# A change to a kernel

A Trainium2 kernel in raw Bass. Each change is traced through the code before it is run; then its result is given, and at the end why.

## The inputs

From the reference program:

~~~python
D_MODEL = 1024
BATCH = 1
SEQ = 256
DEPTH = 1
DEC_BATCH = 8
DEC_SEQ = 4
PAST_LEN = 2048
PAGE_SIZE = 128
D_MIX = D_MODEL
D_RET = D_MIX // 2
D_MOBA = D_MIX - D_RET
RET_HEADS = 4
RET_DK = D_RET // RET_HEADS
RET_DV = D_RET // RET_HEADS
RET_CHUNK = 128
MOBA_HEADS = 8
MOBA_HD = D_MOBA // MOBA_HEADS
MOBA_BLOCK = 256
MOBA_TOPK = 3
MOBA_Q_BLOCK = 64
N_EXPERTS = 32
TOP_K = 4
D_FF = D_MODEL
SWIGLU_LIMIT = 7.0
SWIGLU_ALPHA = 1.702
ROPE_BASE = 10000.0
EPS = 1e-5
D_IN = 4 * D_RET + 3 * D_MOBA
SPLIT_POINTS = (D_RET, 2 * D_RET, 3 * D_RET, 4 * D_RET, 4 * D_RET + D_MOBA, 4 * D_RET + 2 * D_MOBA)
NEG = -1e30
kernel_name = 'hymba_retention_moba_moe_step'
_drawn_inputs = setup_inputs
def setup_inputs(seed: int = 0) -> dict:
    key = jax.random.key(seed)
    ks = jax.random.split(key, 18)
    f32 = jnp.float32
    n_pages = PAST_LEN // PAGE_SIZE
    n_used = DEC_BATCH * n_pages
    n_phys = n_used + n_used // 4
    def nrm(k, shape, s):
        return jax.random.normal(k, shape, f32) * s
    return {
        'x_prompt': nrm(ks[0], (BATCH, SEQ, D_MODEL), 1.0),
        'x_sample': nrm(ks[1], (DEC_BATCH, DEC_SEQ, D_MODEL), 1.0),
        'cache_k': nrm(ks[2], (DEPTH, n_phys, PAGE_SIZE, MOBA_HEADS, MOBA_HD), 1.0),
        'cache_v': nrm(ks[3], (DEPTH, n_phys, PAGE_SIZE, MOBA_HEADS, MOBA_HD), 1.0),
        'state_ret': nrm(ks[4], (DEPTH, DEC_BATCH, RET_HEADS, RET_DK, RET_DV), 0.3),
        'page_table': jax.random.permutation(ks[5], n_phys)[:n_used].reshape(DEC_BATCH, n_pages).astype(jnp.int32),
        'norm1_g': 1.0 + nrm(ks[6], (DEPTH, D_MODEL), 0.02),
        'w_in': nrm(ks[7], (DEPTH, D_MODEL, D_IN), D_MODEL ** -0.5),
        'ret_norm_g': 1.0 + nrm(ks[8], (DEPTH, D_RET), 0.02),
        'w_out': nrm(ks[9], (DEPTH, D_MIX, D_MODEL), D_MIX ** -0.5),
        'norm2_g': 1.0 + nrm(ks[10], (DEPTH, D_MODEL), 0.02),
        'router_w': nrm(ks[11], (DEPTH, D_MODEL, N_EXPERTS), D_MODEL ** -0.5),
        'router_b': nrm(ks[12], (DEPTH, N_EXPERTS), 0.01),
        'w_gate_up': nrm(ks[13], (DEPTH, N_EXPERTS, D_MODEL, 2 * D_FF), D_MODEL ** -0.5),
        'b_gate_up': nrm(ks[14], (DEPTH, N_EXPERTS, 2 * D_FF), 0.01),
        'w_down': nrm(ks[15], (DEPTH, N_EXPERTS, D_FF, D_MODEL), D_FF ** -0.5),
        'b_down': nrm(ks[16], (DEPTH, N_EXPERTS, D_MODEL), 0.01),
        'final_norm_g': 1.0 + nrm(ks[17], (D_MODEL,), 0.02),
    }
def setup_inputs(seed=0):
    import zlib
    import numpy as np
    out = dict(_drawn_inputs(seed))
    spreads = {}
    factors = {'b_gate_up': 8.0, 'b_down': 8.0, 'final_norm_g': 2.853}
    for name, (base, spread) in spreads.items():
        noise = np.random.default_rng([zlib.crc32(name.encode()), seed]).standard_normal(out[name].shape)
        drawn = base * np.exp(spread * noise) if base else spread * noise
        out[name] = __import__('jax').numpy.asarray(drawn.astype(out[name].dtype))
    for name, factor in factors.items():
        out[name] = (out[name] * factor).astype(out[name].dtype)
    return out
~~~

## The kernel

This version passes the check below. Parts that the changes do not touch are left out, as marked.

~~~python
from contextlib import ExitStack
import numpy as np
import concourse.bass as bass
from concourse import mybir
F32 = mybir.dt.float32
I32 = mybir.dt.int32
U32 = mybir.dt.uint32
ALU = mybir.AluOpType
ACT = mybir.ActivationFunctionType
AXX = mybir.AxisListType.X
P = 128
D = 1024
KC = D // P
LP = 256
NS = 32
SEQS = 8
PAGES = 16
TILES = 3
TOK = LP + NS
COLS = (P, P, NS)
E = 32
F2 = 2048
SLOTS = 64
PAIRS = E // 2
ROUNDS = -(-TOK // SLOTS)
# ... lines 26 to 29 left out
RH = 4
MH = 8
SCALE = 64 ** -0.5
# ... lines 33 to 38 left out
GAMMA = [1.0 - 2.0 ** (-5 - h) for h in range(RH)]
def shape_constants():
    parts = []
    def put(name, a):
        full = np.zeros((P, a.shape[1]), np.float32)
        full[: a.shape[0]] = a
# ... lines 45 to 50 stand in the diff
    ang = [(p.astype(np.float32)[:, None] * inv[None]).astype(np.float32) for p in pos]
    for name, f in (("cos", np.cos), ("sin", np.sin)):
        t = np.zeros((P, TILES * half), np.float32)
# ... lines 54 to 73 left out
    put("k_dec", kd)
    put("causal", np.where(n[None, :] <= n[:, None], 0.0, NEG))
# ... lines 76 to 82 stand in the diff
    valid = np.ones((P, TILES))
    valid[NS:, 2] = 0.0
    put("before8", np.tile(np.tril(np.ones((8, 8)), -1).reshape(1, 64), (P, 1)))
    put("valid", valid)
    first_late = sum(a.shape[1] for _, a in parts)
    put("iota", np.tile(np.arange(ROUNDS * SLOTS, dtype=np.float32), (P, 1)))
    put("earlier", np.triu(np.ones((P, P)), 1))
    put("ones", np.ones((P, P)))
    table, at = {"late": (first_late, 0)}, 0
    for name, a in parts:
        table[name] = (at, a.shape[1])
        at += a.shape[1]
    return table, np.ascontiguousarray(np.concatenate([a for _, a in parts], 1))
class Ring:
    def __init__(self, banks, full, empty):
        self.banks, self.full, self.empty, self.n, self.base = banks, full, empty, 0, 0
    def bank(self):
        return self.banks[self.n % 2]
    def wait_empty(self, pe):
        if self.n >= 2:
            pe.wait_ge(self.empty, self.base + (self.n - 1))
    def filled(self, instruction):
        instruction.then_inc(self.full, 1)
        self.n += 1
        return self.n
    def wait_full(self, eng):
        eng.wait_ge(self.full, self.base + (self.n + 1))
    def emptied(self, instruction):
        instruction.then_inc(self.empty, 1)
        self.n += 1
        return self.n
    def loop(self, base):
        self.base = base
    def leave(self, passes, per_pass):
        self.base = 0
        self.n += (passes - 1) * per_pass
def build_kernel(nc, t, table, outs):
    with ExitStack() as ctx:
        def sem(name):
            return ctx.enter_context(nc.semaphore(name))
# ... lines 123 to 126 left out
        psum = ctx.enter_context(nc.psum_tensor("psum", [P, 8, 512], F32))
        def at(start, *dims):
            flat = arena[:, start:start + int(np.prod(dims))]
            if len(dims) == 1:
                return flat
            names = "abcd"[:len(dims)]
            return flat.rearrange(f"p ({' '.join(names)}) -> p {' '.join(names)}",
                                  **dict(zip(names, dims)))
        gu = at(0, KC, F2)
        win = at(0, 3, KC, 512)
# ... lines 137 to 143 stand in the diff
        rot_q = at(DN, TILES, RH, P)
        rot_k = at(DN + 1536, TILES, RH, P)
# ... lines 146 to 152 left out
        def const(name):
            a, n = table[name]
            return consts[:, a:a + n]
        ident = const("ident")
# ... lines 157 to 159 left out
        stat = at(cur, 64); cur += 64
        own_s = at(cur, 2, NS); cur += 2 * NS
        sm = at(cur, 2, 64); cur += 128
        pm = at(cur, 64); cur += 64
        page_sb = at(cur, SEQS * PAGES)[0:1].bitcast(I32); cur += SEQS * PAGES
# ... lines 165 to 170 stand in the diff
        z = at(Z, 3, TILES, 512)
        mv_s = at(cur, 512); cur += 512
        SR = cur; cur += 4096
        s_raw = at(SR, 2, PAGES * P)
# ... lines 175 to 183 stand in the diff
        out_s0, out_s1 = mv_s, pt_sb[:, 0, :]
        assert cur <= WORDS, cur
# ... lines 186 to 225 left out
        before = at(Q + 1114, 2, 64)
# ... lines 227 to 241 left out
        AHEAD = 2
# ... lines 243 to 247 left out
        x_s = t["x_sample"].rearrange("s i d -> (s i) d")
        w_in = t["w_in"][0].rearrange("(k p) e -> p k e", p=P)
# ... lines 250 to 258 stand in the diff
        consts_in, tables_in, gains_in, pages_in, router_in = map(sem, (
# ... lines 260 to 274 stand in the diff
        mvs_ready, mk_stored, mv_stored = map(sem, ("mvs_ready", "mk_stored", "mv_stored"))
        rot_done, kdec_ready, qdec_ready, vblk_ready = map(sem, (
            "rot_done", "kdec_ready", "qdec_ready", "vblk_ready"))
        state_new, state_stored, st2_ready = map(sem, ("state_new", "state_stored", "st2_ready"))
        sig_ready, var_ready, std_ready, ret_ready = map(sem, (
            "sig_ready", "var_ready", "std_ready", "ret_ready"))
        wo_full, y_zero, y_ready, y_std, y_rstd, hn_ready = map(sem, (
            "wo_full", "y_zero", "y_ready", "y_std", "y_rstd", "hn_ready"))
        lg_full, d4_ready, e4_ready, gates_ready, rank_full = map(sem, (
            "lg_full", "d4_ready", "e4_ready", "gates_ready", "rank_full"))
        gt_full, rank_ready, moe_zero = map(sem, ("gt_full", "rank_ready", "moe_zero"))
        over_ready, work_ready = sem("over_ready"), sem("work_ready")
        gu_in = [sem(f"gu_in{i}") for i in range(KC)]
        gu_odd_in = [sem(f"gu_odd_in{i}") for i in range(AHEAD)]
# ... lines 289 to 300 left out
        mark = {}
        block = ctx.enter_context(nc.Block())
        def wait_all(engine, marks):
            for semaphore, value in marks:
                engine.wait_ge(semaphore, value)
        def extra_pairs(engine):
            engine.wait_ge(over_ready, 1)
            return engine.value_load(n_over_i[0:1, 0:1], min_val=0, max_val=EXTRA)
        def load_pages(engine, seqs, done, cache, g, i, wait):
            pages = {}
            for s in seqs:
                row = page_sb[0:1, bass.ds(i * 4 + PAGES * (4 * g + s), 4)]
                pages[s] = nc.values_load_multi_w_load_instructions(
                    row, engines=[engine.engine], min_val=0, max_val=n_phys - 1)[1]
            for j in range(4):
                wait(j)
# ... lines 317 to 326 stand in the diff
            V = Ring((2, 3), d_full, d_empty)
            mm, tr = nc.tensor.matmul, nc.tensor.transpose
            def transposes(ring, blocks, rows=P):
                ring.wait_empty(pe)
                b = ring.bank()
                col = 0
                for src in blocks:
                    m = src.shape[1]
                    last = tr(psum[0:m, b, col:col + rows], src, ident[0:rows, 0:rows])
                    col += rows
                return ring.filled(last)
            def project(b, after_first=lambda: None):
                w = win[:, b % 3]
                pe.wait_ge(win_in[b % 3], 16 * (b // 3 + 1))
                lhs = h_t
                marks = []
                for tile, ring in ((0, A), (1, V)):
                    ring.wait_empty(pe)
                    for k in range(KC):
                        last = mm(psum[:, ring.bank(), :], lhs[:, k, tile * P:(tile + 1) * P],
                                  w[:, k, :], start=k == 0, stop=k == KC - 1)
                    marks.append((ring, ring.filled(last)))
                    if tile == 0:
                        after_first()
                ring = V if b % 2 else A
                ring.wait_empty(pe)
                for k in range(KC):
                    for j in range(4):
                        last = mm(psum[NS * j:NS * (j + 1), ring.bank(), 0:P],
                                  lhs[:, k, LP:TOK], w[:, k, j * P:(j + 1) * P],
                                  start=k == 0, stop=k == KC - 1)
                marks.append((ring, ring.filled(last)))
                mark[f"block{b}"] = (ring.full, ring.n)
                mark[f"z{b}"] = [(r.empty, n) for r, n in marks]
                return marks
            def evacuated(marks):
                for ring, n in marks:
                    pe.wait_ge(ring.empty, n)
            def z_transposes(slot, sample_ring, before=()):
                got = []
                for tile, ring in ((0, A), (1, V), (2, sample_ring)):
                    r = COLS[tile]
# ... lines 369 to 376 stand in the diff
            transposes(V, [gain_in[0:20, :]], 20)
            for tile in range(2):
                pe.wait_ge(x_in[tile], 16)
                for ring, k0 in ((A, 0), (V, 4)):
                    n = transposes(ring, [x_sb[:, tile, k * P:(k + 1) * P] for k in range(k0, k0 + 4)])
            pe.wait_ge(x_scaled, 1)
# ... lines 383 to 433 stand in the diff
                n = transposes(A, [s_raw[:, g, (4 * q + j) * P:(4 * q + j + 1) * P] for j in range(4)])
                mark[f"pt{v}"] = (a_full, n)
                return n
# ... lines 437 to 457 stand in the diff
            def o_transposes(g):
# ... lines 459 to 465 stand in the diff
                V.wait_empty(pe)
                heads = HEADS0[4 * u:4 * u + 4] if u < 2 else HEADS1[2 * (u - 2):2 * (u - 2) + 2]
# ... lines 468 to 478 left out
            pe.wait_ge(p_probs, 1)
            for u in range(6):
# ... lines 481 to 487 stand in the diff
                for c in range(2):
                    for u in range(2):
# ... lines 490 to 577 left out
            pe.wait_ge(d_empty, sc[2])
            pe.wait_ge(state_in, 16)
            sample_retention_output()
            def sample_state(h):
                pe.wait_ge(vblk_ready, h + 1)
                for half in range(2):
                    V.wait_empty(pe)
                    last = mm(psum[:, V.bank(), :], k_dec[0:NS, 2, h, :],
                              v_blk[0:NS, 4 * half:4 * half + 4, :], start=True, stop=True)
# ... lines 587 to 593 stand in the diff
            pt = p_transposes(6)
# ... lines 595 to 597 left out
            pe.wait_ge(a_empty, n_st1)
            retention_output(0)
            retention_output(1)
            pe.wait_ge(own_ready, 1)
            output_part(1, 0, 5, attention)
            sample_state(2)
            pe.wait_ge(o_norm, 1)
            pe.wait_ge(win_in[2], 16 * 3)
# ... lines 606 to 759 left out
        def _(act):
            A = Ring((0, 1), a_full, a_empty)
            chain = [0]
            def link(ins):
                chain[0] += 1
                ins.then_inc(act_step, 1)
                act.wait_ge(act_step, chain[0])
            def copy(out, in_, scale=1.0):
                return nc.scalar.activation(out, in_, ACT.Copy, scale=scale)
            def evacuate(out, rows=P, width=512):
                A.wait_full(act)
                A.emptied(copy(out, psum[0:rows, A.bank(), 0:width]))
            def evacuate_sample(out):
                A.wait_full(act)
                for j in range(4):
                    ins = copy(out[:, P * j:P * (j + 1)], psum[NS * j:NS * (j + 1), A.bank(), 0:P])
                A.emptied(ins)
# ... lines 777 to 782 left out
            def evacuate_t(dst, tile):
                w = COLS[tile]
                A.wait_full(act)
                A.emptied(copy(dst[:, 0:4, tile * P:tile * P + w],
                               psum[:, A.bank(), 0:4 * w].rearrange("p (c w) -> p c w", c=4)))
# ... lines 788 to 794 left out
            def square_root(tiles):
                nc.scalar.activation(stat[:, 3 + tiles.start:3 + tiles.stop], stat[:, tiles], ACT.Sqrt,
                                     scale=1.0 / D, bias=const("eps")).then_inc(x_rms, 1)
            square(2)
            square_root(slice(2, 3))
            act.wait_ge(x_rstd, 1)
            copy(x_sb[0:NS, 2, :], x_sb[0:NS, 2, :], scale=stat[0:NS, 8:9]).then_inc(x_scaled, 1)
            act.wait_ge(d_empty, 1)
# ... lines 803 to 806 left out
            square(1)
# ... lines 808 to 835 stand in the diff
                    s = s_raw[:, g, 256 * b:256 * (b + 1)]
                    ins = nc.scalar.activation(s, s, ACT.Exp, bias=sm[:, g, 24 + b:25 + b],
                                               scale=SCALE, accum_out=sm[:, g, 40 + b:41 + b])
                ins.then_inc(probs_ready, 1)
                nc.scalar.activation(own_s[:, g, :], own_s[:, g, :], ACT.Exp,
                                     bias=sm[:, g, 32:33], scale=SCALE,
                                     accum_out=sm[:, g, 48:49]).then_inc(own_probs, 1)
            def evacuate_pt(v):
                if v >= 2:
# ... lines 845 to 851 stand in the diff
                ins = nc.scalar.activation(s_prompt[:, b, :], s_prompt[:, b, :], ACT.Exp,
                                           bias=pm[:, 16 + b:17 + b], scale=SCALE,
                                           accum_out=pm[:, 32 + b:33 + b])
            for h in range(MH):
                s = s_prompt[:, 8 + 2 * h:10 + 2 * h, :]
                ins = nc.scalar.activation(s, s, ACT.Exp, bias=pm[:, 24 + h:25 + h], scale=SCALE,
                                           accum_out=pm[:, 40 + h:41 + h])
            ins.then_inc(p_exp, 1)
            evacuate_pt(1)
            act.wait_ge(mk_stored, 32)
# ... lines 862 to 961 left out
        def _(dve):
# ... lines 963 to 965 left out
            def link(ins):
                chain[0] += 1
                ins.then_inc(dve_step, 1)
                dve.wait_ge(dve_step, chain[0])
            def evacuate(out, rows=P, width=512):
                V.wait_full(dve)
                V.emptied(v.tensor_copy(out, psum[0:rows, V.bank(), 0:width]))
            def evacuate_sample(out):
                V.wait_full(dve)
                for j in range(4):
                    ins = v.tensor_copy(out[:, P * j:P * (j + 1)], psum[NS * j:NS * (j + 1), V.bank(), 0:P])
                V.emptied(ins)
            def evacuate_scaled(dst, w, tile, chunks, gains):
                V.wait_full(dve)
                for n, k in enumerate(chunks):
                    ins = v.tensor_scalar(dst[:, k, tile * P:tile * P + w],
# ... lines 982 to 984 left out
            def evacuate_t(dst, tile):
                w = COLS[tile]
                V.wait_full(dve)
# ... lines 988 to 993 stand in the diff
            evacuate_scaled(h_t, P, 0, range(4, 8), gain)
            evacuate_scaled(h_t, P, 1, range(4, 8), gain)
            dve.wait_ge(x_rms, 2)
            v.reciprocal(stat[:, 6:8], stat[:, 3:5]).then_inc(x_rstd, 1)
            dve.wait_ge(x_rstd, 2)
            dve.wait_ge(zeroed, 2)
            def evacuate_block(slot):
# ... lines 1001 to 1028 stand in the diff
                v.reduce_sum(gate, s, axis=AXX)
                link(v.reduce_max(peak, s, axis=AXX))
# ... lines 1031 to 1041 left out
                link(v.reduce_max(w[:, 35:36], own_s[:, g, :], axis=AXX))
                link(v.reduce_max(w[:, 33:34], w[:, 34:36], axis=AXX))
# ... lines 1044 to 1055 stand in the diff
                for c in range(4):
                    for u in range(2):
                        dst = mix_t[64 * u:64 * (u + 1), 4 + c, LP + 16 * g:LP + 16 * (g + 1)]
                        ins = v.tensor_copy(dst.rearrange("p (s i) -> p s i", s=4),
# ... lines 1060 to 1069 stand in the diff
                V.wait_full(dve)
                if u < 2:
                    ins = v.tensor_tensor(s_prompt[:, 4 * u:4 * u + 4, :],
                                          psum[:, V.bank(), :].rearrange("p (b t) -> p b t", b=4),
                                          causal.unsqueeze(1).broadcast_to([P, 4, P]), ALU.add)
                else:
                    h = 2 * (u - 2)
                    dst = s_prompt[:, 8 + 2 * h:12 + 2 * h, :].rearrange("p (h b) t -> p h b t", h=2)
                    src = psum[:, V.bank(), :].rearrange("p (h b t) -> p h b t", h=2, b=2)
# ... lines 1079 to 1082 left out
            dve.wait_ge(d_empty, n)
# ... lines 1084 to 1329 left out
            def final_norm(tile):
# ... lines 1331 to 1335 left out
                v.scalar_tensor_tensor(y_out[0:w, tile, :], y[0:w, tile, :], r[0:w], f_gain[0:w, :],
                                       ALU.mult, ALU.mult).then_inc(yo_ready, 1)
# ... lines 1338 to 1344 left out
        def _(pool):
            g_ = nc.gpsimd
            chain = [0]
            def link(ins):
                chain[0] += 1
                ins.then_inc(pool_step, 1)
# ... lines 1351 to 1382 stand in the diff
            wait_all(pool, mark["prompt_o"])
            t1, t2 = tmp[:, :, :, 0:64], tmp[:, :, :, 64:128]
            for slot, dst, waits in ((0, rot_q, mark["z3"]), (1, rot_k, mark["z4"])):
                wait_all(pool, waits)
                src = z[:, slot].rearrange("p t (h d) -> p t h d", h=RH)
# ... lines 1388 to 1395 left out
                pool.sem_inc(rot_done, 1)
# ... lines 1397 to 1419 left out
            pool.wait_ge(*mark["pt7"])
            link(g_.memset(y[:, 2, :], 0.0))
            pool.sem_inc(y_zero, 1)
            wait_all(pool, mark["ret_mix"])
# ... lines 1424 to 1427 left out
            pool.sem_inc(moe_zero, 1)
            pool.wait_ge(*mark["w_out"])
            g_.memset(rankm.rearrange("p a b -> p (a b)"), BIG)
            link(g_.memset(gates.rearrange("p a b -> p (a b)"), 0.0))
# ... lines 1432 to 1444 stand in the diff
                    sp.wait_ge(*mark[f"block{b - 3}"])
# ... lines 1446 to 1472 stand in the diff
                if v == 2:
                    load_block(7)
# ... lines 1475 to 1479 left out
            def load_gu(e, k, one=0):
                src = w_gu[e] if isinstance(e, int) else w_gu[bass.ds(e, 1)].rearrange("a d f -> (a d) f")
                src = src[P * k:P * (k + 1), :]
                if one and k < AHEAD:
                    sp.dma_start(gu_odd[k], src).then_inc(gu_odd_in[k], 16)
                else:
                    sp.dma_start(gu[:, k, :], src).then_inc(gu_in[k], 16)
# ... lines 1487 to 1576 left out
    outs = [nc.dram_tensor(f"out_{i}", shape, F32, kind="ExternalOutput").ap()
            for i, shape in enumerate(_OUTS)]
# ... lines 1579 to 1581 left out
~~~

## The check

Each version is built for the chip and then run in the instruction-level simulator with its race detector on. The run must end, and the outputs must be finite and agree with the reference within bounds. A version can fail by a data race, a semaphore race, a deadlock, NaN or inf, wrong values, a read of memory that it has not written, or a refusal by the build. The simulator fills memory that was never written with NaN and refuses most reads of bytes that still belong to an earlier tile. The race detector takes semaphore waits and drains, with what follows from them, as order. Queue order serves between TensorE's matmuls and transposes, except in the row-tile case below; on another engine it does not order a compute instruction's write after an earlier compute instruction's read, whatever the distance. It also counts as data races, when nothing orders them, two engines on one PSUM bank and 32-partition quadrant, reads included; two matmuls from different row tiles of one tiling mode into one bank and quadrant; and two Pool instructions in which different Q7 cores both read or both write the same 16 partitions, the cores being counted from each operand's start partition. A wait on an engine's compute instruction covers its earlier compute instructions. Most reads of SBUF or PSUM bytes last written under another tensor's name are refused, padding included.

## Change 1, to the kernel above

~~~diff
--- before.py
+++ after.py
@@ -45,6 +45,7 @@
         parts.append((name, full))
     put("ident", np.eye(P))
     put("eps", np.full((P, 1), EPS))
+    put("lane", (np.arange(P) % 32)[:, None])
     half = 64
     inv = (np.float32(10000.0) ** (-np.arange(half, dtype=np.float32) / half)).astype(np.float32)
     pos = [np.arange(P), P + np.arange(P), PAGES * P + np.arange(NS) % 4]
@@ -76,7 +77,7 @@
     own = np.full((P, 2, NS), NEG)
     for g in range(2):
         for r in range(P):
-            s, i = 4 * g + r // 32, r % 4
+            s, i = 4 * g + r % 4, r // 4 % 4
             own[r, g, 4 * s:4 * s + i + 1] = 0.0
     put("own_mask", own.reshape(P, -1))
     put("seq_mask", (seq[:, None] == np.arange(SEQS)[None]) * 1.0)
@@ -137,7 +138,7 @@
         state = at(12288, SEQS, RH, P)
         DN = 16384
         dn = at(DN, KC, D)
-        kt_sb = at(DN, 2, 4, 4, P)
+        kt_sb = at(DN, 2, 4 * 512)
         x_sb = at(DN + 4096, TILES, D)
         pt_prompt = at(DN, 24, P)
         s_prompt = at(DN + 4096, 24, P)
@@ -165,6 +166,7 @@
         cmp = at(cur, 2, 8, 8); cur += 128
         KV = cur; cur += 8192
         kv = at(KV, 4, 4, 512)
+        k_raw = at(KV, 4, 4 * 512)
         HT = cur; cur += 2304
         h_t = at(HT, KC, TOK)
         Z = cur; cur += 4608
@@ -175,9 +177,13 @@
         Q = cur; cur += 3328
         mq_t = at(Q, 4, TOK)
         mk_t = at(Q + 1152, 4, TOK)
-        q_blk = at(Q + 2304, SEQS, 4, NS)
+        qk = at(Q + 2304, 2, 16, NS)
         MX = cur; cur += 2304
         mix_t = at(MX, KC, TOK)
+        q_own = at(MX + D, 2, 4, NS)
+        pages_b = at(MX + D + 256, 2, PAGES).bitcast(I32)
+        k_rows = at(MX + D + 288, 2 * PAGES).bitcast(U32)
+        q_t32 = at(MX + D + 320, P)
         o_sb = (at(SR + 1024, 512), mv_s)
         pt_sb = at(cur, 2, 512); cur += 1024
         pt_own = at(DN + 7936, 2, P)
@@ -250,9 +256,9 @@
         w_out = t["w_out"][0].rearrange("(k p) e -> p k e", p=P)
         w_gu = t["w_gate_up"][0]
         w_dn = t["w_down"][0]
-        ck = t["cache_k"][0].rearrange("n p h d -> n p (h d)")
+        ck = t["cache_k"][0].rearrange("n (b r) h d -> (n b) (r h d)", r=4)
         cv = t["cache_v"][0].rearrange("n p h d -> n p (h d)")
-        n_phys = ck.shape[0]
+        n_phys = cv.shape[0]
         BLOCKS = [4, 5, 6, 0, 1, 2, 3]
         SLOT = [0, 1, 2, 0, 1, 2, 0]
         late_in, st2_stored = sem("late_in"), sem("st2_stored")
@@ -260,15 +266,19 @@
             "consts_in", "tables_in", "gains_in", "pages_in", "router_in"))
         x_in = [sem(f"x_in{i}") for i in range(TILES)]
         win_in = [sem(f"win_in{i}") for i in range(3)]
-        kv_in = [sem(f"kv_in{i}") for i in range(4)]
-        kv_pool_in = [sem(f"kv_pool_in{i}") for i in range(4)]
+        v_in = [sem(f"v_in{i}") for i in range(4)]
+        k_in = [sem(f"k_in{i}") for i in range(4)]
+        v_pages_in = sem("v_pages_in")
+        k_rows_ready, k_trans, k_scored = map(sem, ("k_rows_ready", "k_trans", "k_scored"))
+        qt_ready, qk_zero, qk_ready, q_own_ready, o_recip = map(sem, (
+            "qt_ready", "qk_zero", "qk_ready", "q_own_ready", "o_recip"))
         state_in, y_in, fg_in, bias_in = map(sem, ("state_in", "y_in", "fg_in", "bias_in"))
         a_full, a_empty, d_full, d_empty = map(sem, ("a_full", "a_empty", "d_full", "d_empty"))
         act_step, dve_step, pool_step = map(sem, ("act_step", "dve_step", "pool_step"))
         zeroed = sem("zeroed")
-        x_rms, x_rstd, x_scaled, qblk_ready = map(sem, ("x_rms", "x_rstd", "x_scaled", "qblk_ready"))
+        x_rms, x_rstd, x_scaled = map(sem, ("x_rms", "x_rstd", "x_scaled"))
         own_full, own_ready = sem("own_full"), sem("own_ready")
-        qk_done, s_evac = sem("qk_done"), sem("s_evac")
+        s_evac = sem("s_evac")
         soft_bias, probs_ready, own_probs = map(sem, ("soft_bias", "probs_ready", "own_probs"))
         v_used, o_norm = sem("v_used"), sem("o_norm")
         p_bias, p_exp, p_probs = map(sem, ("p_bias", "p_exp", "p_probs"))
@@ -317,10 +327,8 @@
                 for s in seqs:
                     engine.dma_start(kv[:, j, s, :], cache[bass.ds(pages[s][j], 1)].rearrange("a p n -> p (a n)"))\
                         .then_inc(done[j], 16)
-        SP_SEQS, POOL_SEQS = (0, 1, 2), (3,)
-        def k_pages(engine, seqs, done, g, i):
-            load_pages(engine, seqs, done, ck, g, i, lambda j: engine.wait_ge(
-                d_full, i * 8 + (mark["k_base"] + 32 * g + 2 * j - 6)))
+        K_UNITS = 2 * PAGES
+        UNITS_IN = (2, 4, 4, 4, 4, 5, 5, 4)
         @block.tensor
         def _(pe):
             A = Ring((0, 1), a_full, a_empty)
@@ -369,8 +377,6 @@
                     n = transposes(ring, [z[0:r, slot, tile, c * P:(c + 1) * P] for c in range(4)], r)
                     got.append((ring, n))
                 return got
-            pe.sem_inc(qk_done, 2)
-            pe.sem_inc(s_evac, 1)
             pe.sem_inc(u_read, 1)
             pe.wait_ge(consts_in, 16)
             pe.wait_ge(gains_in, 48)
@@ -383,51 +389,78 @@
             n_x = transposes(A, [x_sb[0:NS, 2, k * P:(k + 1) * P] for k in range(KC)], NS)
             pe.wait_ge(a_empty, n_x)
             pe.wait_ge(d_empty, V.n)
-            mq = project(0)
-            mk = project(1)
-            evacuated(mq)
-            mqt = z_transposes(0, A)
-            evacuated(mk)
-            mark["mq_t"] = [(r.empty, n) for r, n in mqt]
-            mkt = z_transposes(1, V)
-            mv = project(2)
-            pe.wait_ge(qblk_ready, 1)
-            evacuated(mkt)
+            def sample_part(b):
+                pe.wait_ge(win_in[b % 3], 16 * (b // 3 + 1))
+                w = win[:, b % 3]
+                A.wait_empty(pe)
+                for k in range(KC):
+                    for j in range(4):
+                        last = mm(psum[NS * j:NS * (j + 1), A.bank(), 0:P],
+                                  h_t[:, k, LP:TOK], w[:, k, j * P:(j + 1) * P],
+                                  start=k == 0, stop=k == KC - 1)
+                return A.filled(last)
+            def k_unit(u):
+                g, n = u // PAGES, u % PAGES
+                bank = (4, 6)[u // 4 % 2]
+                pe.wait_ge(k_trans, u + 1)
+                if u % 4 == 0 and u >= 8:
+                    pe.wait_ge(s_evac, u // 4 - 1)
+                kt = kt_sb[:, u % 2, :].rearrange("p (e t) -> p e t", e=16)
+                for x in range(4):
+                    for c in range(4):
+                        last = mm(psum[NS * c:NS * (c + 1), bank, P * (n % 4):P * (n % 4 + 1)],
+                                  qk[:, g, 4 * c + x, :], kt[:, 4 * c + x, :],
+                                  start=x == 0, stop=x == 3)
+                last.then_inc(k_scored, 1)
+            def prompt_part(b, tile, first, units):
+                pe.wait_ge(win_in[b % 3], 16 * (b // 3 + 1))
+                w = win[:, b % 3]
+                A.wait_empty(pe)
+                bank = A.bank()
+                for k in range(KC):
+                    last = mm(psum[:, bank, :], h_t[:, k, tile * P:(tile + 1) * P],
+                              w[:, k, :], start=k == 0, stop=k == KC - 1)
+                    if k == KC - 1:
+                        n = A.filled(last)
+                    if first == 0 and tile == 0 and b == 0 and k == 5:
+                        pe.wait_ge(qk_ready, 1)
+                    for u in range(first + units * k // KC, first + units * (k + 1) // KC):
+                        k_unit(u)
+                return n
+            def slot_transposes(slot):
+                return [transposes(A, [z[0:COLS[tile], slot, tile, c * P:(c + 1) * P] for c in range(4)],
+                                   COLS[tile]) for tile in range(TILES)]
+            q_bank = A.bank()
+            mark["q_sample"] = (a_full, sample_part(0), q_bank)
+            prompt_part(0, 0, 0, 2)
+            mq = prompt_part(0, 1, 2, 4)
+            mark["block0"] = (a_full, A.n)
+            prompt_part(1, 0, 6, 4)
+            prompt_part(1, 1, 10, 4)
+            mk = sample_part(1)
+            mark["block1"] = (a_full, A.n)
+            mark["z1"] = [(a_empty, mk)]
+            pe.wait_ge(a_empty, mq)
+            slot_transposes(0)
+            prompt_part(2, 0, 14, 4)
+            pe.wait_ge(a_empty, mk)
+            mkt = slot_transposes(1)
+            prompt_part(2, 1, 18, 5)
+            pe.wait_ge(q_own_ready, 1)
+            pe.wait_ge(a_empty, mkt[2])
             for g in range(2):
                 for c in range(4):
-                    for s in range(4):
-                        last = mm(psum[NS * s:NS * (s + 1), 5, NS * g:NS * (g + 1)],
-                                  q_blk[:, 4 * g + s, c, :], mk_t[:, c, LP:TOK],
-                                  start=c == 0, stop=c == 3)
+                    last = mm(psum[NS * c:NS * (c + 1), 5, NS * g:NS * (g + 1)],
+                              q_own[:, g, c, :], mk_t[:, c, LP:TOK], start=True, stop=True)
             last.then_inc(own_full, 1)
-            mark["k_base"] = V.n
-            for g in range(2):
-                a0, v0 = A.n, V.n
-                with pe.Fori(0, 4) as i:
-                    A.loop(i * 8)
-                    V.loop(i * 8)
-                    def scores(j):
-                        pe.wait_ge(a_empty, i * 8 + (a0 + 2 * j + 2))
-                        pe.wait_ge(d_empty, i * 8 + (v0 + 2 * j + 2))
-                        if j == 0:
-                            pe.wait_ge(s_evac, i + (4 * g + 1))
-                        for c in range(4):
-                            for s in range(4):
-                                last = mm(psum[NS * s:NS * (s + 1), 4, P * j:P * (j + 1)],
-                                          q_blk[:, 4 * g + s, c, :], kt_sb[:, j % 2, s, c, :],
-                                          start=c == 0, stop=c == 3)
-                        last.then_inc(qk_done, 1)
-                    for j in range(4):
-                        pe.wait_ge(kv_in[j], i * 48 + 48 * (4 * g + 1))
-                        pe.wait_ge(kv_pool_in[j], i * 16 + 16 * (4 * g + 1))
-                        for s in range(4):
-                            transposes(A if s < 2 else V,
-                                       [kv[:, j, s, c * P:(c + 1) * P] for c in range(4)])
-                        if j:
-                            scores(j - 1)
-                    scores(3)
-                A.leave(4, 8)
-                V.leave(4, 8)
+            mv = sample_part(2)
+            mark["block2"] = (a_full, A.n)
+            mark["z2"] = [(a_empty, mv)]
+            prompt_part(3, 0, 23, 5)
+            prompt_part(3, 1, 28, 4)
+            n_rq = sample_part(3)
+            mark["block3"] = (a_full, A.n)
+            mark["z3"] = [(a_empty, n_rq)]
             def p_transposes(v):
                 g, q = v // 4, v % 4
                 pe.wait_ge(probs_ready, g + 1)
@@ -437,21 +470,27 @@
             def own_transposes(g):
                 pe.wait_ge(own_probs, g + 1)
                 V.wait_empty(pe)
-                return V.filled(tr(psum[0:NS, V.bank(), 0:P], own_s[:, g, :], ident))
+                tr(psum[0:NS, V.bank(), 0:P], own_s[:, g, :], ident)
+                pe.wait_ge(o_recip, g + 1)
+                for s in range(4):
+                    last = mm(psum[NS * s:NS * (s + 1), V.bank(), P:P + 1], ident[:, s::4], sm[:, g, 50:51],
+                              start=True, stop=True)
+                return V.filled(last)
             def values(v, n_pt, n_own=None):
                 g, q = v // 4, v % 4
                 pe.wait_ge(a_empty, n_pt)
                 if q == 0:
+                    pe.wait_ge(s_evac, 8)
                     pe.wait_ge(d_empty, n_own)
                     pe.wait_ge(mvs_ready, 1)
                     for s in range(4):
-                        mm(psum[NS * s:NS * (s + 1), 6 + g, :], pt_own[0:NS, g, NS * s:NS * (s + 1)],
+                        mm(psum[NS * s:NS * (s + 1), 6 + g, :], pt_own[0:NS, g, s::4],
                            mv_s[0:NS, :], start=True, stop=False, skip_group_check=True)
                 for j in range(4):
-                    pe.wait_ge(kv_in[j], 48 * 8 + 64 * (v + 1))
+                    pe.wait_ge(v_in[j], 64 * (v + 1))
                     for s in range(4):
                         last = mm(psum[NS * s:NS * (s + 1), 6 + g, :],
-                                  pt_sb[:, v % 2, j * P + NS * s:j * P + NS * (s + 1)],
+                                  pt_sb[:, v % 2, j * P + s:(j + 1) * P:4],
                                   kv[:, j, s, :], start=False, stop=q == 3 and j == 3,
                                   skip_group_check=True)
                     last.then_inc(v_used, 1)
@@ -459,7 +498,6 @@
                 pe.wait_ge(o_norm, g + 1)
                 n = transposes(V, [o_sb[g][:, c * P:(c + 1) * P] for c in range(4)])
                 mark[f"o_t{g}"] = (d_full, n)
-            project(3)
             pt = p_transposes(0)
             po = own_transposes(0)
             for u in range(6):
@@ -481,7 +519,7 @@
                 n = transposes(V if u % 2 else A, [s_prompt[:, 4 * u + j, :] for j in range(4)])
             pe.wait_ge(a_empty, A.n)
             pe.wait_ge(d_empty, V.n)
-            evacuated(mv)
+            pe.wait_ge(a_empty, mv)
             for half, ring in ((0, A), (1, V)):
                 ring.wait_empty(pe)
                 b = ring.bank()
@@ -587,7 +625,7 @@
                     V.filled(last)
                 mark[f"vblk{h}"] = (V.full, V.n)
             attention, retention = range(4, 8), range(4)
-            pe.wait_ge(s_evac, 9)
+            pe.wait_ge(s_evac, 8)
             evacuated(prompt_mix)
             pe.wait_ge(win_in[1], 16 * 3)
             sample_state(0)
@@ -808,28 +846,50 @@
             square_root(slice(0, 2))
             act.wait_ge(x_rstd, 2)
             act.wait_ge(zeroed, 2)
-            def evacuate_block(slot):
+            def evacuate_block(slot, tile=0):
                 A.wait_full(act)
-                A.emptied(copy(z[:, slot, 0, :], psum[:, A.bank(), :], scale=stat[:, 6:7]))
+                A.emptied(copy(z[:, slot, tile, :], psum[:, A.bank(), :], scale=stat[:, 6 + tile:7 + tile]))
+            def evacuate_scores(n):
+                act.wait_ge(k_scored, 4 * n + 4)
+                copy(s_raw[:, n // 4, 512 * (n % 4):512 * (n % 4 + 1)], psum[:, (4, 6)[n % 2], :])\
+                    .then_inc(s_evac, 1)
+            act.wait_ge(qt_ready, 1)
+            evacuate_sample(z[0:NS, 0, 2, :])
             evacuate_block(0)
+            evacuate_scores(0)
+            evacuate_block(0, 1)
+            evacuate_scores(1)
+            evacuate_block(1)
+            evacuate_scores(2)
+            evacuate_block(1, 1)
+            evacuate_sample(z[0:NS, 1, 2, :])
+            evacuate_t(mq_t, 0)
+            evacuate_t(mq_t, 1)
+            evacuate_t(mq_t, 2)
+            act.wait_ge(a_empty, A.n)
+            act.wait_ge(qk_zero, 2)
+            for u in range(2):
+                for g in range(2):
+                    dst = q_own[64 * u:64 * (u + 1), g, :, 16 * u:16 * (u + 1)]
+                    src = mq_t[64 * u:64 * (u + 1), :, LP + 16 * g:LP + 16 * (g + 1)]
+                    ins = copy(dst.rearrange("p c (i s) -> p c s i", i=4), src.rearrange("p c (s i) -> p c s i", s=4))
+            ins.then_inc(q_own_ready, 1)
+            evacuate_scores(3)
+            evacuate_block(2)
+            evacuate_t(mk_t, 0)
+            evacuate_t(mk_t, 1)
+            evacuate_t(mk_t, 2)
+            evacuate_scores(4)
+            evacuate_block(2, 1)
+            evacuate_sample(z[0:NS, 2, 2, :])
+            act.wait_ge(a_empty, A.n)
+            copy(mv_s[0:NS, :], z[0:NS, 2, 2, :]).then_inc(mvs_ready, 1)
+            evacuate_scores(5)
+            evacuate_block(0)
+            evacuate_scores(6)
+            evacuate_block(0, 1)
+            evacuate_scores(7)
             evacuate_sample(z[0:NS, 0, 2, :])
-            evacuate_block(1)
-            evacuate_t(mq_t, 0)
-            evacuate_t(mq_t, 2)
-            evacuate_t(mk_t, 0)
-            evacuate_block(2)
-            evacuate_sample(z[0:NS, 2, 2, :])
-            for g in range(2):
-                with act.Fori(0, 4) as i:
-                    A.loop(i * 8)
-                    for j in range(4):
-                        for s in range(2):
-                            if s == 0:
-                                act.wait_ge(qk_done, i * 4 + (16 * g + j + 1))
-                            evacuate(kt_sb[:, j % 2, s].rearrange("p c t -> p (c t)"))
-                    act.wait_ge(qk_done, i * 4 + (16 * g + 4 + 2))
-                    copy(s_raw[:, g, bass.ds(i * 512, 512)], psum[:, 4, :]).then_inc(s_evac, 1)
-                A.leave(4, 8)
             def probabilities(g):
                 act.wait_ge(soft_bias, g + 1)
                 for b in range(8):
@@ -845,7 +905,6 @@
                     act.wait_ge(v_used, 4 * (v - 1))
                 evacuate(pt_sb[:, v % 2, :])
             probabilities(0)
-            evacuate_block(0)
             evacuate_pt(0)
             act.wait_ge(p_bias, 1)
             for b in range(MH):
@@ -988,6 +1047,9 @@
                 V.emptied(v.tensor_copy(dst[:, 0:4, tile * P:tile * P + w],
                                         psum[:, V.bank(), 0:4 * w].rearrange("p (c w) -> p c w", c=4)))
             evacuate(gain, width=20)
+            dve.wait_ge(pages_in, 64)
+            v.tensor_scalar(k_rows, pages_b.rearrange("p g n -> p (g n)"), 32.0, const("lane"),
+                            ALU.mult, ALU.add).then_inc(k_rows_ready, 1)
             dve.wait_ge(x_rms, 1)
             v.reciprocal(stat[:, 8:9], stat[:, 5:6]).then_inc(x_rstd, 1)
             dve.wait_ge(d_empty, 1)
@@ -1001,28 +1063,28 @@
                 V.wait_full(dve)
                 V.emptied(v.tensor_scalar(z[:, slot, 1, :], psum[:, V.bank(), :], stat[:, 7:8], None,
                                           ALU.mult))
-            evacuate_block(0)
-            evacuate_block(1)
-            evacuate_sample(z[0:NS, 1, 2, :])
-            evacuate_t(mq_t, 1)
-            evacuate_t(mk_t, 1)
-            evacuate_t(mk_t, 2)
-            evacuate_block(2)
-            dve.wait_ge(own_full, 1)
-            dve.wait_ge(tables_in, 16)
-            v.tensor_tensor(own_s.rearrange("p g t -> p (g t)"), psum[:, 5, 0:2 * NS],
-                            const("own_mask"), ALU.add).then_inc(own_ready, 1)
-            for g in range(2):
-                with dve.Fori(0, 4) as i:
-                    V.loop(i * 8)
-                    for j in range(4):
-                        for s in range(2, 4):
-                            if s == 2:
-                                dve.wait_ge(qk_done, i * 4 + (16 * g + j + 1))
-                            evacuate(kt_sb[:, j % 2, s].rearrange("p c t -> p (c t)"))
-                V.leave(4, 8)
+            q_full, q_n, q_bank = mark["q_sample"]
+            dve.wait_ge(q_full, q_n)
+            v.transpose(q_t32, psum[:, q_bank, 0:P]).then_inc(qt_ready, 1)
+            dve.wait_ge(qt_ready, 1)
+            dve.wait_ge(qk_zero, 1)
+            for s in range(4):
+                for c in range(4):
+                    src = q_t32[32 * c:32 * (c + 1), :].rearrange("p (u w g s i) -> p s u g w i", u=2, w=2, g=2, s=4)
+                    for u in range(2):
+                        dst = qk[32 * s:32 * (s + 1), :, 4 * c + 2 * u:4 * c + 2 * u + 2,
+                                 16 * u + s:16 * (u + 1):4]
+                        ins = v.tensor_copy(dst, src[:, s, u])
+            ins.then_inc(qk_ready, 1)
+            def k_transposes(first, last):
+                for u in range(first, last):
+                    dve.wait_ge(k_in[u % 4], 16 * (u // 4 + 1))
+                    if u >= 2:
+                        dve.wait_ge(k_scored, u - 1)
+                    v.transpose(kt_sb[:, u % 2, :].rearrange("p (e b r) -> p r e b", e=16, b=32),
+                                k_raw[:, u % 4, :]).then_inc(k_trans, 1)
             def choose(g):
-                dve.wait_ge(s_evac, 4 * (g + 1) + 1)
+                dve.wait_ge(s_evac, 4 * (g + 1))
                 s = s_raw[:, g, :].rearrange("p (b t) -> p b t", b=8)
                 w = sm[:, g, :]
                 gate, peak, bias = w[:, 0:8], w[:, 8:16], w[:, 24:32]
@@ -1044,12 +1106,8 @@
                 link(v.tensor_scalar(w[:, 32:33], w[:, 33:34], -SCALE, None, ALU.mult))
                 v.tensor_scalar(bias, bias, w[:, 32:33], None, ALU.add).then_inc(soft_bias, 1)
             def normalise(g):
-                dve.wait_ge(own_probs, g + 1)
-                w = sm[:, g, :]
-                link(v.reduce_sum(w[:, 49:50], w[:, 40:49], axis=AXX))
-                link(v.reciprocal(w[:, 50:51], w[:, 49:50]))
                 dve.wait_ge(v_used, 16 * (g + 1))
-                v.tensor_scalar(o_sb[g], psum[:, 6 + g, :], w[:, 50:51], None, ALU.mult).then_inc(o_norm, 1)
+                v.tensor_scalar(o_sb[g], psum[:, 6 + g, :], sm[:, g, 51:52], None, ALU.mult).then_inc(o_norm, 1)
             def heads_to_mix(g):
                 V.wait_full(dve)
                 ps = psum[:, V.bank(), :].rearrange("p (c s h i) -> p c s h i", c=4, s=4, h=MH)
@@ -1060,10 +1118,21 @@
                                             ps[64 * u:64 * (u + 1), c, :, 2 * c + u, :])
                 V.emptied(ins)
             def evacuate_own(g):
-                evacuate(pt_own[0:NS, g, :], rows=NS, width=P)
+                dve.wait_ge(own_probs, g + 1)
+                w = sm[:, g, :]
+                link(v.reduce_sum(w[:, 49:50], w[:, 40:49], axis=AXX))
+                v.reciprocal(w[:, 50:51], w[:, 49:50]).then_inc(o_recip, 1)
+                V.wait_full(dve)
+                v.tensor_copy(w[:, 51:52], psum[:, V.bank(), P:P + 1])
+                V.emptied(v.tensor_copy(pt_own[0:NS, g, :], psum[0:NS, V.bank(), 0:P]))
+            k_transposes(0, 25)
+            dve.wait_ge(own_full, 1)
+            dve.wait_ge(tables_in, 16)
+            v.tensor_tensor(own_s.rearrange("p g t -> p (g t)"), psum[:, 5, 0:2 * NS],
+                            const("own_mask"), ALU.add).then_inc(own_ready, 1)
+            dve.wait_ge(own_ready, 1)
             choose(0)
-            evacuate_block(0)
-            evacuate_sample(z[0:NS, 0, 2, :])
+            k_transposes(25, K_UNITS)
             evacuate_own(0)
             causal = const("causal")
             for u in range(6):
@@ -1351,32 +1420,17 @@
                 pool.wait_ge(pool_step, chain[0])
             link(g_.memset(stat, 0.0))
             pool.sem_inc(zeroed, 1)
-            link(g_.memset(z.rearrange("p a b c -> p (a b c)"), 0.0))
+            link(g_.memset(z[:, :, 2, :], 0.0))
             pool.sem_inc(zeroed, 1)
-            link(g_.memset(q_blk.rearrange("p a b c -> p (a b c)"), 0.0))
-            pool.wait_ge(pages_in, 16)
-            load_pages(pool, POOL_SEQS, kv_pool_in, ck, 0, 0, lambda j: None)
-            wait_all(pool, mark["mq_t"])
-            for c in range(4):
-                for u in range(2):
-                    h = 2 * c + u
-                    ins = g_.tensor_copy(q_blk[64 * u:64 * (u + 1), :, c, 4 * h:4 * h + 4],
-                                         mq_t[64 * u:64 * (u + 1), c, LP:TOK].rearrange("p (s i) -> p s i", s=SEQS))
-            ins.then_inc(qblk_ready, 1)
-            def store(prompt, sampled, slot, done):
-                pool.dma_start(prompt[0, 0].rearrange("(t p) h d -> p t (h d)", p=P),
-                               z[:, slot, 0:2, :]).then_inc(done, 16)
-                pool.dma_start(sampled[0].rearrange("s i h d -> (s i) (h d)"),
-                               z[0:NS, slot, 2, :]).then_inc(done, 16)
-            wait_all(pool, mark["z1"])
-            store(outs[2], outs[5], 1, mk_stored)
-            wait_all(pool, mark["z2"])
-            g_.tensor_copy(mv_s[0:NS, :], z[0:NS, 2, 2, :]).then_inc(mvs_ready, 1)
-            store(outs[3], outs[6], 2, mv_stored)
-            for i in range(1, 4):
-                k_pages(pool, POOL_SEQS, kv_pool_in, 0, i)
-            with pool.Fori(0, 4) as i:
-                k_pages(pool, POOL_SEQS, kv_pool_in, 1, i)
+            g_.memset(qk.rearrange("p a b c -> p (a b c)"), 0.0).then_inc(qk_zero, 1)
+            g_.memset(q_own.rearrange("p a b c -> p (a b c)"), 0.0).then_inc(qk_zero, 1)
+            pool.wait_ge(k_rows_ready, 1)
+            for u in range(K_UNITS):
+                if u >= 4:
+                    pool.wait_ge(k_trans, u - 3)
+                pool.indirect_dma_start(out=k_raw[:, u % 4, :], out_offset=None, in_=ck,
+                                        in_offset=bass.IndirectOffsetOnAxis(ap=k_rows[:, u:u + 1], axis=0),
+                                        bounds_check=n_phys * 32 - 1).then_inc(k_in[u % 4], 16)
             cos, sin = (const(n).rearrange("p (t f) -> p t f", t=TILES).unsqueeze(2)
                         .broadcast_to([P, TILES, RH, 64]) for n in ("cos", "sin"))
             pool.wait_ge(tables_in, 16)
@@ -1432,13 +1486,16 @@
             pool.sem_inc(moe_zero, 1)
         @block.sync
         def _(sp):
-            head = table["eps"][0] + 1
+            head = table["lane"][0] + 1
             sp.dma_start(consts[:, 0:head], t["shape_consts"][:, 0:head]).then_inc(consts_in, 16)
             sp.dma_start(x_sb[0:NS, 2, :], x_s).then_inc(x_in[2], 16)
             sp.dma_start(x_sb[:, 0, :], x_p[:, 0, :]).then_inc(x_in[0], 16)
             sp.dma_start(gain_in[0:8, :], t["norm1_g"][0].rearrange("(k p) -> k p", p=P)).then_inc(gains_in, 16)
             sp.dma_start(gain_in[8:16, :], t["norm2_g"][0].rearrange("(k p) -> k p", p=P)).then_inc(gains_in, 16)
             sp.dma_start(gain_in[16:20, :], t["ret_norm_g"][0].rearrange("(k p) -> k p", p=P)).then_inc(gains_in, 16)
+            rows = t["page_table"].rearrange("(g s) n -> s g n", s=4)
+            for s in range(4):
+                sp.dma_start(pages_b[32 * s:32 * (s + 1)], rows[s].partition_broadcast(32)).then_inc(pages_in, 16)
             sp.dma_start(x_sb[:, 1, :], x_p[:, 1, :]).then_inc(x_in[1], 16)
             def load_block(b):
                 if b >= 3:
@@ -1446,27 +1503,30 @@
                 src = w_in[:, :, 512 * BLOCKS[b]:512 * (BLOCKS[b] + 1)] if b < 7 else \
                     w_out[:, :, 512 * (b - 7):512 * (b - 6)]
                 sp.dma_start(win[:, b % 3], src).then_inc(win_in[b % 3], 16)
+            def store(prompt, sampled, slot, done):
+                sp.dma_start(prompt[0, 0].rearrange("(t p) h d -> p t (h d)", p=P),
+                             z[:, slot, 0:2, :]).then_inc(done, 16)
+                sp.dma_start(sampled[0].rearrange("s i h d -> (s i) (h d)"),
+                             z[0:NS, slot, 2, :]).then_inc(done, 16)
             load_block(0)
-            sp.dma_start(page_sb[:, :], t["page_table"].rearrange("(a s) n -> a (s n)", a=1)).then_inc(pages_in, 16)
             load_block(1)
             sp.dma_start(consts[:, head:], t["shape_consts"][:, head:ncols]).then_inc(tables_in, 16)
-            sp.wait_ge(pages_in, 16)
-            load_pages(sp, SP_SEQS, kv_in, ck, 0, 0, lambda j: None)
+            sp.dma_start(page_sb[:, :], t["page_table"].rearrange("(a s) n -> a (s n)", a=1)).then_inc(v_pages_in, 16)
             load_block(2)
             load_block(3)
+            wait_all(sp, mark["z1"])
+            store(outs[2], outs[5], 1, mk_stored)
             load_block(4)
-            k_pages(sp, SP_SEQS, kv_in, 0, 1)
-            k_pages(sp, SP_SEQS, kv_in, 0, 2)
-            k_pages(sp, SP_SEQS, kv_in, 0, 3)
-            with sp.Fori(0, 4) as i:
-                k_pages(sp, SP_SEQS, kv_in, 1, i)
+            wait_all(sp, mark["z2"])
+            store(outs[3], outs[6], 2, mv_stored)
+            sp.wait_ge(v_pages_in, 16)
             for v in range(8):
                 def wait(j, v=v):
                     if v == 0:
-                        sp.wait_ge(d_full, mark["k_base"] + 64 + 2 * j - 6)
+                        sp.wait_ge(k_trans, K_UNITS - 3 + j)
                     else:
                         sp.wait_ge(v_used, 4 * (v - 1) + j + 1)
-                load_pages(sp, range(4), kv_in, cv, v // 4, v % 4, wait)
+                load_pages(sp, range(4), v_in, cv, v // 4, v % 4, wait)
                 if v == 0:
                     load_block(5)
                     load_block(6)
~~~

### Trace

1. The diff in order.
 - Constants: `lane` (p % 32) is added and the `own_mask` row mapping changes.
 - Views: `kt_sb` is flattened, `k_raw` overlays `kv`, `qk` replaces `q_blk`, and `q_own`, `pages_b`, `k_rows`, `q_t32` lie inside `mix_t`.
 - `ck` becomes rows of 4 tokens. Semaphores `k_in`, `v_in`, `k_trans`, `k_scored`, `qk_zero`, `qk_ready`, `qt_ready`, `q_own_ready`, `o_recip` are new.
 - PE: ring A alone serves blocks 0 to 3; `k_unit` writes banks 4 and 6; own scores go to bank 5; `own_transposes` gains four one-column matmuls; `values` reads with stride 4.
 - ACT: all evacuations of blocks 0 to 3, eight `evacuate_scores`, the `q_own` copies, `mv_s`.
 - DVE: `k_rows`, `q_t32`, `qk`, `k_transposes`, and `sm` column 51.
 - Pool: memsets and 32 indirect DMAs. SP: page broadcast, stores, V loads.

2. Views in words. `q_blk` held 8·4·32 = 1024 and `qk` holds 2·16·32 = 1024. `kt_sb` stays at 4096, ending where `x_sb` starts. From MX+1024: `q_own` 256, `pages_b` 32, `k_rows` 32, `q_t32` 128, ending at 1472 of 2304. Growth is one constant column. What else early code might keep in MX is in lines left out.

3. K rows. Partition 32s+b of `pages_b` holds the pages of sequences s and 4+s; `32.0` times page plus `lane` gives row page·32+b, at most 5119 if there are 160 pages, exact in fp32. `lane` follows `eps`, so `head` covers it. DVE reads it after `evacuate(gain)`, whose `d_full` comes from PE after `pe.wait_ge(consts_in, 16)`. Page bytes: `dve.wait_ge(pages_in, 64)` is all four DMAs. Pool waits on `k_rows_ready`.

4. K layout. `k_raw[32s+b]` is r·512+32e+p. The Trainium skill says DVE transposes independent 32×32 blocks, so block (r,e) gives element [32s+p, b]. The output view `p r e b` of (e b r) puts it at e·128+4b+r, and 4b+r is the token in the page. Input has one free dim and output three, equal counts of 2048; whether the builder wants equal shapes is not shown.

5. Q layout. `q_t32[32c+p, 32(2u+w)+16g+4s+i]` is feature 128c+64u+32w+p. It goes to `qk[32s+p, g, 4c+2u+w, 16u+4i+s]`. `k_unit` multiplies element 4c+x with `kt` element 4c+x, so row 32c+16u+4i+s is head 2c+u, query i, sequence s; other quadrants contribute the zeros of the memset. The new mask uses s = r % 4 and i = r // 4 % 4, which agrees. `q_own` uses the same columns.

6. Is `qk` read too early? In `prompt_part(0, 0, 0, 2)`, k=3 gives range(2·3//8, 2·4//8) = (0,1), so unit 0 is issued at k=3, while `qk_ready` is awaited only at k=5. Unit 0 first does `pe.wait_ge(k_trans, 1)`. That increment is on a DVE compute instruction placed after every `qk` copy, and a wait on an engine's compute instruction covers its earlier compute instructions. DVE had itself waited for `qk_zero` ≥ 1, the `qk` memset. The late wait is redundant and the read is ordered.

7. K buffers. Unit 4 into `k_raw` slot 0 waits k_trans ≥ 1; unit 31 waits 28, which is unit 27 transposed. `k_in[3]` for unit 31 wants 16·8 = 128, and each slot has one DMA in flight. `kt_sb`: unit 2 waits k_scored 1, unit 17 waits 16, unit 31 waits 30. V loads into slot j wait k_trans 29+j, exactly unit 28+j, the last user of that slot.

8. Score banks. Groups alternate 4, 6. Unit 8 waits s_evac 1 (group 0), unit 16 waits 3 (group 2), unit 28 waits 6 (group 5). ACT reads group n after k_scored 4n+4. Start flags clear bits over bank × quadrant, but each unit ends its four-matmul sums per quadrant before the next unit starts; data survives. The open projection group is in bank 0 or 1. Bank 6 is reused by `values` only after `s_evac` 8.

9. Ring A order. PE fills: sample0, 00, 01, 10, 11, sample1, three transposes, 20, three transposes, 21, sample2, 30, 31, sample3. ACT empties in that same order. Deadlock by interleaving? First trips: 01 needs sample0 emptied; units 2 to 5 let scores 0 run; unit 8 in part 10 needs scores 0, which needs only k_scored 4. Middle: unit 16 in part 20 needs scores 2, which waits for units 8 to 11 from earlier parts; the second transpose of slot 1 needs part 20 emptied, behind scores 3, whose unit 15 is already issued. Last: unit 28 in part 31 needs scores 5 (unit 23, in part 30), and ACT's preceding sample2 is filled. No cycle.

10. DVE against PE. `k_transposes(0, 25)` last waits k_scored 23, that is units 0 to 22, all through part (2,1). PE then posts `own_full` after `q_own_ready` and `mkt[2]`, both from ACT without DVE beyond unit 22. `choose(0)` waits s_evac 4; units up to 15 suffice. The remaining seven transposes then feed parts 30 and 31.

11. First-bank conflict: DVE reads `q_bank` for `q_t32` and ACT reads the same bank; `act.wait_ge(qt_ready, 1)` separates them. The refill of that bank waits for ACT's release.

12. Own path. `own_transposes` waits `o_recip`; DVE posts it in `evacuate_own` before waiting on V, after `own_probs` covers columns 40 to 48. Matmul with `ident[:, s::4]` puts row 4m+s at 32s+m, matching `pt_own[..., s::4]` and `pt_sb` stride 4. Column 51 is read by `normalise` after `v_used`; PE had waited `d_empty` of the following DVE copy, so that RAW is ordered. Quadrant 0 receives the transpose and then a start matmul: the start clears bits only.

13. Stores and loads. z1 is complete at `a_empty` mk, z2 at mv, since ACT is in order. Pool's z3 wait is the last sample evacuation. Block marks cover the last reads of each `win` slot. ACT's `mv_s` copy waits `a_empty` for its own writes first. Slot 0 is rewritten for block 3 after ACT has met the `a_full` of the slot-0 transposes.

14. Late writes to `mix_t` over `k_rows` and `q_own`: attention output follows scores that follow every `k_in` and the own matmul; `heads_to_mix` is behind PE transposes. For `q_t32`, DVE's later write is ordered through `qk` → PE → DVE waits, not by queue order alone. Retention writers are left out.

15. Weighing: no ordering, layout or count fault was found. The riskiest new access is unit 0's read of `qk` ahead of its named wait, closed by `pe.wait_ge(k_trans, u + 1)`. What remains is builder acceptance of the DVE transpose with a reshaped output, and unseen users of MX. The forecast is that the version passes.

Verdict before the run: it passes the check (chance of passing: 78 in 100).

### Result

The version passed the check. It also gave the right result on a Trainium2 chip.

## Why change 1 passed

A near version failed with a semaphore race:

~~~text
SemaphoreRace: DVE (I-2707) waits for semaphore $105 pages_in >= 64, which can be met by SP (I-3707) (incremented it to 16), SP (I-3708) (incremented it to 32), SP (I-3709) (incremented it to 48), SP (I-3710) (incremented it to 64) and also by SP (I-3708) (incremented it to 32), SP (I-3709) (incremented it to 48), SP (I-3710) (incremented it to 64), SP (I-3715) (incremented it to 80): on hardware the wait may pass after either.
~~~

From that version to this one:

~~~diff
--- before.py
+++ after.py
@@ -269,4 +269,5 @@
         v_in = [sem(f"v_in{i}") for i in range(4)]
         k_in = [sem(f"k_in{i}") for i in range(4)]
+        v_pages_in = sem("v_pages_in")
         k_rows_ready, k_trans, k_scored = map(sem, ("k_rows_ready", "k_trans", "k_scored"))
         qt_ready, qk_zero, qk_ready, q_own_ready, o_recip = map(sem, (
@@ -430,6 +431,6 @@
                 return [transposes(A, [z[0:COLS[tile], slot, tile, c * P:(c + 1) * P] for c in range(4)],
                                    COLS[tile]) for tile in range(TILES)]
-            sample_part(0)
-            mark["q_sample"] = (a_full, A.n)
+            q_bank = A.bank()
+            mark["q_sample"] = (a_full, sample_part(0), q_bank)
             prompt_part(0, 0, 0, 2)
             mq = prompt_part(0, 1, 2, 4)
@@ -1063,6 +1064,7 @@
                 V.emptied(v.tensor_scalar(z[:, slot, 1, :], psum[:, V.bank(), :], stat[:, 7:8], None,
                                           ALU.mult))
-            dve.wait_ge(*mark["q_sample"])
-            v.transpose(q_t32, psum[:, 0, 0:P]).then_inc(qt_ready, 1)
+            q_full, q_n, q_bank = mark["q_sample"]
+            dve.wait_ge(q_full, q_n)
+            v.transpose(q_t32, psum[:, q_bank, 0:P]).then_inc(qt_ready, 1)
             dve.wait_ge(qt_ready, 1)
             dve.wait_ge(qk_zero, 1)
@@ -1510,5 +1512,5 @@
             load_block(1)
             sp.dma_start(consts[:, head:], t["shape_consts"][:, head:ncols]).then_inc(tables_in, 16)
-            sp.dma_start(page_sb[:, :], t["page_table"].rearrange("(a s) n -> a (s n)", a=1)).then_inc(pages_in, 16)
+            sp.dma_start(page_sb[:, :], t["page_table"].rearrange("(a s) n -> a (s n)", a=1)).then_inc(v_pages_in, 16)
             load_block(2)
             load_block(3)
@@ -1518,5 +1520,5 @@
             wait_all(sp, mark["z2"])
             store(outs[3], outs[6], 2, mv_stored)
-            sp.wait_ge(pages_in, 80)
+            sp.wait_ge(v_pages_in, 16)
             for v in range(8):
                 def wait(j, v=v):
~~~

The place that the message names is the DVE wait before `k_rows`. `dve.wait_ge(pages_in, 64)` must mean that all four `pages_b` broadcasts have landed, because `v.tensor_scalar(k_rows, ...)` reads all 128 partitions. Four DMAs of 16 make exactly 64, so the wait holds only if nothing else adds to `pages_in` without being ordered behind the wait or behind those four increments.

In the passing version `page_sb` increments `v_pages_in`, and SP waits `sp.wait_ge(v_pages_in, 16)` before the V loads. The four broadcasts are then the only increments of `pages_in`.

In the near version the `page_sb` DMA also incremented `pages_in`, and SP waited for 80. The message lists two ways to 64: I-3707 to I-3710, or I-3708 to I-3710 with I-3715. By the order of the SP code I-3715 is the `page_sb` load; the message does not name its buffer. In the second case the first broadcast, partitions 0 to 31, need not have landed when DVE reads it. The diff also mends a second fault, which the message does not report: PE fills ring A three times before `sample_part(0)`, so the sample queries are in bank 1, while the near version's DVE transpose read bank 0.

The deciding rule is the message's; the Trainium skill's DMA page supports it: completion is not FIFO per issuing engine, and DMAs in flight on one semaphore can fill each other's count. The near version on a chip: not run. This version gave the right result on one.

The trace in hindsight. The forecast was right. Step 3 decided the real risk, with "`dve.wait_ge(pages_in, 64)` is all four DMAs", but it did not name the fifth load or say that `v_pages_in` keeps it out of the count; step 1 also leaves `v_pages_in` off its list. The build and run settle the doubt in steps 4 and 15 about the builder accepting the DVE transpose with a three-dimension output. Steps 2, 14 and 15 rested on left-out lines for other users of `mix_t`; the passing check found no conflict there.

To carry over. When a change adds a wait for a partial count on a DMA semaphore, list every DMA that increments it and check that any increment beyond that count comes only after the wait or after the increments it counts, or has its own semaphore.
